# A change to a kernel

A Trainium2 kernel in Tile. Each change is traced through the code before it is run; then its result is given, and at the end why.

## The inputs

From the reference program:

~~~python
D_MODEL = 2048
BATCH = 1
SEQ = 512
DEPTH = 1
DEC_BATCH = 8
DEC_SEQ = 4
PAST_LEN = 512
PAGE_SIZE = 128
SB_HEADS = 8
SB_HEAD_DIM = 128
SB_WIDTH = SB_HEADS * SB_HEAD_DIM
SB_QBLOCK = 128
SB_SPAN_MIN = 4.0
SB_SPAN_MAX = 4096.0
GDN_HEADS = 8
GDN_KEY_DIM = 128
GDN_VAL_DIM = 128
GDN_QK_WIDTH = GDN_HEADS * GDN_KEY_DIM
GDN_V_WIDTH = GDN_HEADS * GDN_VAL_DIM
GDN_CONV = 4
GDN_CONV_CH = 2 * GDN_QK_WIDTH + GDN_V_WIDTH
GDN_CHUNK = 64
MIX_WIDTH = SB_WIDTH + GDN_V_WIDTH
N_MEM = 256
X_HEADS = 4
X_HEAD_DIM = 128
X_WIDTH = X_HEADS * X_HEAD_DIM
FFN_HIDDEN = -(-8 * D_MODEL // (3 * 256)) * 256
IN_SPLITS = (SB_WIDTH, SB_WIDTH, SB_WIDTH, GDN_QK_WIDTH, GDN_QK_WIDTH, GDN_V_WIDTH, GDN_HEADS, GDN_HEADS, GDN_V_WIDTH)
IN_WIDTH = 3 * SB_WIDTH + 2 * GDN_QK_WIDTH + 2 * GDN_V_WIDTH + 2 * GDN_HEADS
EPS = 1e-6
kernel_name = 'hybrid_stickbreak_gdeltanet_decode_step'
~~~

The reference program's inputs, by name, type and shape:

~~~text
x_prompt: float32 [1, 512, 2048]
x_sample: float32 [8, 4, 2048]
mem_prompt: float32 [1, 256, 2048]
cache_sb_k: float32 [1, 40, 128, 8, 128]
cache_sb_v: float32 [1, 40, 128, 8, 128]
page_table: int32 [8, 4]
state_gdn: float32 [1, 8, 8, 128, 128]
state_gdn_conv: float32 [1, 8, 3, 3072]
cache_mem_k: float32 [1, 8, 256, 4, 128]
cache_mem_v: float32 [1, 8, 256, 4, 128]
norm_mix_g: float32 [1, 2048]
w_in: float32 [1, 2048, 7184]
sb_q_norm_g: float32 [1, 128]
sb_k_norm_g: float32 [1, 128]
sb_logit_bias: float32 [1, 8]
gdn_conv_w: float32 [1, 4, 3072]
gdn_a_log: float32 [1, 8]
gdn_dt_bias: float32 [1, 8]
gdn_out_norm_g: float32 [1, 128]
w_out: float32 [1, 2048, 2048]
norm_x_g: float32 [1, 2048]
norm_mem_g: float32 [1, 2048]
w_xq: float32 [1, 2048, 512]
w_mk: float32 [1, 2048, 512]
w_mv: float32 [1, 2048, 512]
x_q_norm_g: float32 [1, 128]
x_k_norm_g: float32 [1, 128]
w_xo: float32 [1, 512, 2048]
norm_ffn_g: float32 [1, 2048]
w_gate_up: float32 [1, 2048, 11264]
w_down: float32 [1, 5632, 2048]
~~~

## The kernel

This version passes the check below. Parts that the changes do not touch are left out, as marked.

~~~python
import math
from contextlib import ExitStack
import concourse.bass as bass
import concourse.tile as tile
from concourse import mybir
from concourse._compat import with_exitstack
F32 = mybir.dt.float32
F32R = mybir.dt.float32r
I32 = mybir.dt.int32
AF = mybir.ActivationFunctionType
ALU = mybir.AluOpType
PSUM = bass.MemoryType.PSUM
P = 128
D = 2048
KD = D // P
NP = 512
NS = 32
T = NP + NS
HT = T // 2
# ... lines 20 to 26 left out
FFN_CHUNKS = (7, 7, 6, 6, 6, 6, 6)
# ... lines 28 to 31 left out
def first_consts(c):
# ... lines 33 to 35 left out
    def ones(name, shape, v=1.0, pool=None):
        t = (pool or c.cst).tile(shape, F32, name=name)
        nc.gpsimd.memset(t, v)
        return t
    c.sel_, c.ones_ = sel, ones
    c.ident = ones("ident", [P, P])
    sel(c.ident, [[-1, P]], 1, 0, ALU.is_equal, 0.0)
    c.ones = ones("ones", [P, P])
    c.eps = ones("eps", [P, 1], EPS)
    c.one = ones("one", [P, 1])
def build_consts(c):
    nc, pb, sel, ones = c.nc, c.pb, c.sel_, c.ones_
    c.tri = ones("tri", [P, P], pool=pb)
    sel(c.tri, [[1, P]], -1, 0, ALU.is_ge, 0.0)
    c.sfx = ones("sfx", [P, P], pool=pb)
    sel(c.sfx, [[-1, P]], 1, -1, ALU.is_ge, 0.0)
    c.cm = ones("cm", [P, P], pool=pb)
    sel(c.cm, [[1, P]], -1, -1, ALU.is_ge, 0.0)
    c.neg = ones("neg", [P, P], 0.0, pool=pb)
    sel(c.neg, [[1, P]], -1, 0, ALU.is_ge, NEG)
    c.m1 = ones("m1", [P, P], pool=pb)
    sel(c.m1, [[-1, P]], 1, -1, ALU.is_equal, 0.0)
    nc.gpsimd.memset(c.m1.rearrange("p (a b) -> p a b", b=2)[:, :, 1:2], 0.0)
    c.m1t = ones("m1t", [P, P], pool=pb)
# ... lines 60 to 62 left out
    for s in (2, 16, 32, 64):
        t = ones(f"lev{s}", [P, P], pool=pb)
# ... lines 65 to 74 left out
    c.tri4 = ones("tri4", [P, P], pool=pb)
    blk(c.tri4)
    sel(c.tri4, [[1, P]], -1, 0, ALU.is_ge, 0.0)
    c.neg4 = ones("neg4", [P, P], 0.0, pool=pb)
    blk(c.neg4, NEG)
    sel(c.neg4, [[1, P]], -1, 0, ALU.is_ge, NEG)
    c.cm4 = ones("cm4", [P, P], pool=pb)
    blk(c.cm4)
    sel(c.cm4, [[1, P]], -1, -1, ALU.is_ge, 0.0)
    c.blk4 = ones("blk4", [P, P], pool=pb)
    blk(c.blk4)
    c.sel4 = ones("sel4", [P, 32], pool=pb)
    blk(c.sel4, inner=1)
    c.selw = ones("selz", [P, 192], 0.0)
    c.selz = c.selw[:, 64:128]
    for part in range(2):
        sel(c.selz, [[-64, 2], [8, 8], [-1, 4]], 1, -56 - 4 * part, ALU.not_equal, 1.0)
    c.selv = ones("selv", [P, 64], 0.0)
    for part in range(2):
        sel(c.selv, [[-4, 4], [-32, 4], [-1, 4]], 1, -16 * part, ALU.not_equal, 1.0)
    c.id16 = ones("id16", [32, 256])
# ... lines 96 to 106 left out
def head_rows(c):
    nc = c.nc
    v = c.pb.tile([P, 3, 8], F32, name="heads")
# ... lines 110 to 126 left out
def load_cols(c, name, rows):
    nc = c.nc
    n = sum(r.shape[0] for r in rows)
    nat = c.tt("t")
    o = 0
    for r in rows:
        nc.sync.dma_start(nat[o : o + r.shape[0], 0:P], r)
        o += r.shape[0]
    ps = c.aux()
    nc.tensor.transpose(ps[:, :n], nat[:n, 0:P], c.ident[:n, :n])
    t = c.cst.tile([P, n], F32, name=name)
    nc.vector.tensor_copy(t, ps[:, :n])
    return t
def rsq(c, out, in_, scale, pw=-0.5, eps=None):
    nc = c.nc
    n = in_.shape[0]
    nc.scalar.activation(out, in_, AF.Ln, bias=c.eps[:n] if eps is None else eps, scale=scale)
    nc.scalar.activation(out, out, AF.Exp, scale=pw)
def weights(c, w, k0, nk, c0, n=P):
    nc = c.nc
    raw = c.w.tile([P, 8, P], F32, tag="wr", name="wr", bufs=4)
    nc.sync.dma_start(raw[:, :nk, :n], w[k0 * P : (k0 + nk) * P, c0 : c0 + n].rearrange("(k p) m -> p k m", p=P))
    hi = c.w.tile([P, 8, P], F32R, tag="wh", name="wh", bufs=3)
    lo = c.w.tile([P, 8, P], F32R, tag="wl", name="wl", bufs=3)
    nc.scalar.copy(hi[:, :nk, :n], raw[:, :nk, :n])
    nc.vector.tensor_sub(lo[:, :nk, :n], raw[:, :nk, :n], hi[:, :nk, :n].bitcast(F32))
    return hi, lo
def products(c, ps, w, k, act, first, last, n=P):
    wh, wl = w
    ah, al = act
    for i, (l, r) in enumerate(((wh, ah), (wh, al), (wl, ah))):
        for h in range(2):
            c.nc.tensor.matmul(
                ps[:n, h, :HT], l[:, k, :n], r[:, h * HT : (h + 1) * HT],
# ... lines 161 to 172 stand in the diff
def halves(ap):
    return ap.rearrange("p (a b) -> p a b", b=HT)
def split(c, x, g, hi=None, lo=None):
    nc = c.nc
    hi = hi or c.act.tile([P, T], F32R, tag="ah", name="ah", bufs=KD)
    lo = lo or c.act.tile([P, T], F32R, tag="al", name="al", bufs=KD)
    if g is None:
        nc.scalar.copy(hi, x)
        nc.vector.tensor_sub(lo, x, hi.bitcast(F32))
    else:
        nc.scalar.activation(hi, x, AF.Identity, scale=g)
        nc.vector.scalar_tensor_tensor(lo, x, g, hi.bitcast(F32), ALU.mult, ALU.subtract)
    return hi, lo
class Stats:
    def __init__(self, c):
        self.c, self.n = c, 0
        self.acc = c.tt("acc")
    def add(self, x):
        nc = self.c.nc
        if self.n == 0:
            nc.scalar.activation(self.acc, x, AF.Square)
        else:
            s = self.c.tt("sq")
            nc.scalar.activation(s, x, AF.Square)
            nc.vector.tensor_add(self.acc, self.acc, s)
        self.n += 1
    def rstd(self, name):
        c, nc = self.c, self.c.nc
        ps = c.mm()
        for h in range(2):
            nc.tensor.matmul(ps[:, h, :HT], c.ones, self.acc[:, h * HT : (h + 1) * HT], start=True, stop=True)
        r = c.cst.tile([P, T], F32, tag="rstd", name=name, bufs=2)
        rsq(c, halves(r), ps[:, :, :HT], 1.0 / D)
        return r
def load_x(c, wload):
    nc = c.nc
    c.xT = c.dram.tile([KD, P, T], F32, name="xT")
    c.oT = c.dram.tile([KD, P, T], F32, name="oT")
    ss = c.cst.tile([P, 5, 4], F32, name="ssx")
    nat = c.tt("gnat")
    nc.sync.dma_start(nat[:KD, 0:P], c.norm_mix.rearrange("o (m p) -> (o m) p", p=P))
    xp, xs = [], []
    for q in range(4):
        cols = slice(q * 512, (q + 1) * 512)
        xp.append([c.pb.tile([P, 512], F32, tag="b2", name="xn", bufs=7) for _ in range(4)])
        for a in range(4):
            nc.sync.dma_start(xp[q][a], c.x_prompt[0, a * P : (a + 1) * P, cols])
        xs.append(c.tt("xs"))
        nc.sync.dma_start(xs[q][:NS, :512], c.x_sample.rearrange("b s d -> (b s) d")[:, cols])
        wload(q)
    ps = c.aux()
    nc.tensor.transpose(ps[:, :KD], nat[:KD, 0:P], c.ident[:KD, :KD])
    g = c.cst.tile([P, KD], F32, name="g_mix")
    nc.vector.tensor_copy(g, ps[:, :KD])
    x = []
    for k in range(KD):
        q, kq = divmod(k, 4)
        ps = c.aux()
# ... lines 231 to 238 left out
        hi = c.act.tile([P, T], F32R, tag="ah", name="ah", bufs=KD)
        lo = c.act.tile([P, T], F32R, tag="al", name="al", bufs=KD)
        gk = g[:, k : k + 1]
        xc = xst[:, kq * NS : (kq + 1) * NS]
        nc.scalar.activation(hi[:, :NP], ps, AF.Identity, scale=gk)
        nc.vector.scalar_tensor_tensor(lo[:, :NP], ps, gk, hi[:, :NP].bitcast(F32), ALU.mult, ALU.subtract)
        nc.vector.tensor_scalar(hi[:, NP:], xc, gk, None, ALU.mult)
        nc.vector.scalar_tensor_tensor(lo[:, NP:], xc, gk, hi[:, NP:].bitcast(F32), ALU.mult, ALU.subtract)
        x.append(c.tt("xk"))
# ... lines 248 to 255 left out
        yield hi, lo
    for k in range(KD - 6, KD):
# ... lines 258 to 262 left out
    rsq(c, r[:, :5], r[:, :5], 1.0 / D)
# ... lines 264 to 267 left out
    c.rstd = c.cst.tile([P, T], F32, tag="rstd", name="rstd0", bufs=2)
    ps = c.aux()
    for a in range(4):
        nc.tensor.matmul(ps[:, a * P : (a + 1) * P], c.ones, dg[:, a * P : (a + 1) * P], start=True, stop=True)
    nc.scalar.copy(c.rstd[:, :NP], ps)
    ps = c.aux()
    nc.tensor.matmul(ps[:, :NS], c.ones[:NS], dgs[:NS], start=True, stop=True)
    nc.scalar.copy(c.rstd[:, NP:], ps[:, :NS])
def first_projections(c):
    nc = c.nc
    w = [[None, None], [None, None]]
# ... lines 279 to 285 stand in the diff
        acts.append(a)
        for i in range(2):
            products(c, ps[i], w[i][k // 8], k % 8, a, k == 0, k == KD - 1)
    return acts, ps
def evac(c, ps, out, rstd):
    c.nc.vector.tensor_mul(halves(out), ps[:, :, :HT], halves(rstd))
class Side:
    def __init__(self, active=2):
        self.hi, self.lo, self.on = [], [], []
        self.now, self.credit, self.ratio, self.active = 0.0, 0.0, 0.5, active
    def put(self, g, low=False):
        e = [g, 0.0]
        (self.lo if low else self.hi).append(e)
        return e
    def start(self, e):
        for q in (self.hi, self.lo):
            if e in q:
                q.remove(e)
                self.on.append(e)
    def step(self, e):
        try:
            v = next(e[0])
        except StopIteration:
            self.on.remove(e)
            return
        cost, lat = v if isinstance(v, tuple) else (v, 1.5)
        self.now += cost
        self.credit -= cost
        e[1] = self.now + lat
    def pick(self):
        for e in self.on:
            if e[1] <= self.now:
                return e
        q = self.hi or self.lo
        if len(self.on) < self.active and q:
            e = q[0]
            self.start(e)
            return e
    def tick(self, dense):
        self.now += dense
        if not (self.on or self.hi or self.lo):
            self.credit = 0.0
            return
        self.credit = min(self.credit + dense * self.ratio, 8.0)
        while self.credit > 0:
            e = self.pick()
            if e is None:
                break
            self.step(e)
    def finish(self, e):
        self.start(e)
        while e in self.on:
            self.step(e)
    def drain(self):
        while self.on or self.hi or self.lo:
# ... lines 341 to 351 stand in the diff
        raw.append(t)
    return raw
def sb_head(c, h, raw):
    nc = c.nc
    ss = c.small([P, 8])
    hat = []
    for i in range(2):
        ps = transposes(c, raw[i])
        sumsq(c, ps, ss[:, i * 4 :])
        r = ss[:, i * 4 : i * 4 + 4]
        rsq(c, r, r, 1.0 / P)
# ... lines 363 to 365 left out
        ps = transposes(c, nat)
        t = c.tt("hat")
        nc.scalar.activation(t[:, :NP], ps, AF.Identity, scale=(c.g_q, c.g_k)[i])
        hat.append(t)
# ... lines 370 to 374 left out
    ps = transposes(c, raw[2])
# ... lines 376 to 384 left out
        ps = c.aux()
# ... lines 386 to 392 left out
    for j in (3, 2, 1, 0):
        n = NP - j * P
        ps = c.aux()
        nc.tensor.matmul(ps[:, :n], c.sfx, sps[j][:, :n], start=True, stop=run is None)
        if run is not None:
            nc.tensor.matmul(ps[:, P:n], c.ones, run[:, : n - P], start=False, stop=True)
# ... lines 399 to 405 left out
    ps = c.aux()
# ... lines 407 to 410 left out
    nc.sync.dma_start(c.oT[h][:, :NP], o[:, :NP])
# ... lines 412 to 426 left out
def sb_sample(c, g):
    nc = c.nc
    q, k, v = (x[:, g * 4 : g * 4 + 4, :].rearrange("p h t -> p (h t)") for x in c.sbs)
    ps = c.aux()
    for i, x in enumerate((q, k)):
        sq = c.tt("sq")
        nc.vector.tensor_mul(sq[:, :P], x, x)
        nc.tensor.matmul(ps[:, i * P : (i + 1) * P], c.ones, sq[:, :P], start=True, stop=True)
    r = c.tt("r")
    rsq(c, r[:, :256], ps[:, :256], 1.0 / P)
# ... lines 437 to 439 left out
    ps = c.aux()
# ... lines 441 to 448 left out
    ps = c.aux()
# ... lines 450 to 455 left out
    ps = c.aux()
# ... lines 457 to 460 left out
    ps = c.aux()
# ... lines 462 to 471 left out
        ps = yield from sample_logits(c, q, h2 * 2, load, 2)
# ... lines 473 to 484 left out
    for p in (2, 1, 0):
        cols, nxt = slice(p * P, (p + 1) * P), slice((p + 1) * P, (p + 2) * P)
        nc.gpsimd.tensor_add(run[:, cols], run[:, nxt], sp[:, nxt])
    yield 0.1, 6.0
    ps = c.aux()
    nc.tensor.matmul(ps, c.sfx, sp[:, :512], start=True, stop=False)
    nc.tensor.matmul(ps, c.ones, run[:, :512], start=False, stop=True)
    weight(c, ls, ps, 512)
    yield 1.7, 3.0
    ps = yield from sample_values(c, ls, PAGES, lambda b, p: load_pages(c, c.cache_v, [b * PAGES + p], g * 4, 4))
    nc.vector.tensor_add(own[:, :P], own[:, :P], ps[:, :P])
    nc.sync.dma_start(c.oT[g * 4 : g * 4 + 4, :, NP:].rearrange("h p t -> p h t"), own[:, :P].rearrange("p (h t) -> p h t", h=4))
def parts(c, src, vector=True):
    nc = c.nc
    hi, lo = (c.tp("part") for _ in range(2))
    nc.scalar.copy(hi[:, :512], src)
    nc.vector.tensor_sub(lo[:, :512], src, hi[:, :512].bitcast(F32))
    return hi[:, :512], lo[:, :512]
def sample_logits(c, q, h0, load, n, ps=None, col=0):
# ... lines 504 to 519 left out
        ps = c.aux()
# ... lines 521 to 537 left out
def sample_values(c, w, n, load):
    nc = c.nc
    win = []
    for i in range(0, n, 2):
        t = c.tp("win")
# ... lines 543 to 547 left out
        win.append(t)
# ... lines 549 to 552 left out
    for half in range(2):
        o = c.tt("os")
        for b4 in range(4):
# ... lines 556 to 582 left out
def gates(c, acts, rstd):
    nc, pb = c.nc, c.pb
    ps = project(c, c.w_in, 0, 6144, acts, n=16)
    ab = c.tt("ab")
    nc.vector.tensor_mul(halves(ab)[:16], ps[:16, :, :HT], halves(rstd)[:16])
# ... lines 588 to 590 left out
    raw = pb.tile([P, 2, 34], F32, name="abraw")
    for i in range(2):
        nc.vector.tensor_copy(raw[:, i, :32].rearrange("p (a h) -> p a h", h=8), pt[:, :64].rearrange("p (a x) -> p a x", x=16)[:, :, i * 8 : i * 8 + 8])
        for g in range(2):
            nc.sync.dma_start(raw[:, i, 32 + g : 33 + g], ab[i * 8 + g * 4 : i * 8 + g * 4 + 4, NP:])
    ga, gb = raw[:, 0, :], raw[:, 1, :]
# ... lines 597 to 613 left out
    ps = c.aux()
    nc.tensor.matmul(ps[:, 0:32], c.tri, g[:, 0:32], start=True, stop=True)
    nc.tensor.matmul(ps[:, 32:34], c.tri4, g[:, 32:34], start=True, stop=True)
    nc.tensor.matmul(ps[:, 64:96], c.ones, g[:, 0:32], start=True, stop=True)
# ... lines 618 to 627 left out
    ps = c.aux()
# ... lines 629 to 642 left out
def invert16(c, gt):
# ... lines 644 to 648 left out
    def whole(x):
        return x[: P * 512].rearrange("(p x) -> p x", x=512)
    def blocks(x):
        v = x.rearrange("(b x) -> b x", b=8)[:, :8192].rearrange("b (r a i) -> b a r i", r=16, a=4)[:, :, :, :16]
        return [v[:, a] for a in range(4)]
    nc.sync.dma_start(whole(src), gt[:, :512])
    for a, x in enumerate(blocks(src)):
        nc.sync.dma_start(g[a * 8 : a * 8 + 8].rearrange("p (r i) -> p r i", r=16), x)
# ... lines 657 to 663 stand in the diff
        nc.vector.tensor_reduce(tv[:, i, :i], p3, mybir.AxisListType.X, ALU.add)
    for a, x in enumerate(blocks(dst)):
# ... lines 666 to 672 stand in the diff
    gv = v3(gt, nc_)
    def wide(m):
        return bc(m.rearrange("p (o i) -> p o i", o=1), [P, nc_, P])
    def transposed(x):
        ps = transposes(c, x, nc_)
        t = c.tt("TT")
        nc.scalar.copy(t[:, : nc_ * P], ps[:, : nc_ * P])
        return t
    if levels[0] == 16:
        tr = yield from invert16(c, gt)
        tt = transposed(tr)
    else:
        ps = transposes(c, gt, nc_)
        tr, tt = c.tt("T"), c.tt("TT")
        nc.vector.tensor_mul(v3(tr, nc_), v3(ps, nc_), wide(c.m1))
        nc.vector.tensor_sub(v3(tr, nc_), wide(c.ident), v3(tr, nc_))
        nc.gpsimd.tensor_mul(v3(tt, nc_), gv, wide(c.m1t))
        nc.gpsimd.tensor_sub(v3(tt, nc_), wide(c.ident), v3(tt, nc_))
    yield 0.12 * nc_
    for s in levels:
        trv, ttv = v3(tr, nc_), v3(tt, nc_)
        x = c.tt("X")
        xv = v3(x, nc_)
        ps = c.aux()
# ... lines 697 to 712 stand in the diff
    for a in range(n):
        c.nc.tensor.transpose(ps[:, a * P : (a + 1) * P], src[:, a * P : (a + 1) * P], c.ident)
    return ps
def sumsq(c, ps, out, n=4):
    junk = c.tt("junk")
    for a in range(n):
        c.nc.scalar.activation(junk[:, a * P : (a + 1) * P], ps[:, a * P : (a + 1) * P], AF.Square, accum_out=out[:, a : a + 1])
def col(ap, n):
# ... lines 721 to 723 left out
def gdn_scalars(c, ssq, ssk, sel, n):
# ... lines 725 to 734 left out
    rsq(c, f, ssq, 1.0)
# ... lines 736 to 739 left out
def gdn_conv(c, m, ps, rstd):
    nc = c.nc
    raw = c.tt("cr")
    nc.gpsimd.memset(raw[:, 0:3], 0.0)
    nc.vector.tensor_mul(raw[:, 3 : 3 + HT], ps[:, 0, :HT], rstd[:, :HT])
    nc.vector.tensor_mul(raw[:, 3 + HT : 3 + NP], ps[:, 1, : NP - HT], rstd[:, HT:NP])
    nc.vector.tensor_mul(
        c.raws[:, m, :, 3:7], ps[:, 1, NP - HT : HT].rearrange("p (b t) -> p b t", t=4), rstd[:, NP:].rearrange("p (b t) -> p b t", t=4)
    )
    nc.gpsimd.tensor_copy(c.convp[:, :, m], raw[:, NP : NP + 3])
    acc = c.tr("cv")[:, :NP]
    w = c.wc[:, m, :]
    nc.scalar.activation(acc, raw[:, 0:NP], AF.Identity, scale=w[:, 0:1])
    for j in range(1, 4):
# ... lines 754 to 763 stand in the diff
    q, k, v = qkv
    ss = c.small([P, 8])
    sumsq(c, transposes(c, q), ss[:, 0:4])
    psk = transposes(c, k)
    sumsq(c, psk, ss[:, 4:8])
    kn = c.tt("kn")
    nc.vector.tensor_copy(kn[:, :NP], psk)
    yield 0.9, 4.0
# ... lines 772 to 806 left out
    tt = res[0]
    st = None
    on = c.tt("on")
    so = c.small([P, 8])
    for a in range(4):
        cols = slice(a * P, (a + 1) * P)
        if st is None:
            rr = vv[:, cols]
        else:
            ps = c.aux()
            nc.tensor.matmul(ps[:, :P], k[:, cols], st, start=True, stop=True)
            r = c.tt("R")
            rr = r[:, :P]
# ... lines 820 to 832 stand in the diff
        if st is None:
            nc.vector.tensor_copy(new, pss[:, :P])
        else:
            nc.vector.scalar_tensor_tensor(new, st, at(c.gend, a), pss[:, :P], ALU.mult, ALU.add)
        pso = c.aux()
        if st is not None:
            nc.tensor.matmul(pso[:, :P], qd[:, cols], st, start=True, stop=False)
        nc.tensor.matmul(pso[:, :P], dec[:, cols], ve[:, :P], start=st is None, stop=True)
        junk = c.tt("junk")
# ... lines 842 to 848 stand in the diff
    ps = transposes(c, on)
    o = c.tt("o")
    nc.scalar.activation(o[:, :NP], ps, AF.Identity, scale=c.g_out)
    nc.sync.dma_start(c.oT[8 + h][:, :NP], o[:, :NP])
    yield 0.5
def out_norm(c, f, so, n):
    nc = c.nc
# ... lines 856 to 858 left out
    rsq(c, m, m, 1.0 / P)
    nc.vector.tensor_mul(f, f, m)
def gdn_sample(c, g):
    nc = c.nc
    qk_, v_ = c.tt("sqk"), c.tt("sv")
    for i, x in enumerate((qk_[:, 0:P], qk_[:, P : 2 * P], v_[:, 0:P])):
# ... lines 865 to 868 left out
        for j in range(4):
            w = bc(c.wc[:, m : m + 4, j : j + 1].rearrange("p m (o u) -> p m o u", u=1), [P, 4, 8, 4])
# ... lines 871 to 876 left out
    ps = c.aux()
# ... lines 878 to 895 left out
    ps = c.aux()
# ... lines 897 to 899 left out
    ps = c.aux()
# ... lines 901 to 905 left out
    tt = res[0]
# ... lines 907 to 910 left out
        for b4 in range(2):
# ... lines 912 to 922 left out
    ps = transposes(c, qk, 2)
# ... lines 924 to 929 left out
    ps = c.aux()
# ... lines 931 to 935 left out
    ps = c.aux()
    nc.tensor.matmul(ps[:, :P], dec[:, :P], ve[:, :P], start=True, stop=True)
    on = c.tt("on")
    nc.vector.tensor_add(on[:, :P], ps[:, :P], r[:, P : 2 * P])
    so = c.small([P, 2])
    nc.scalar.activation(on[:, P : 2 * P], on[:, :P], AF.Square, accum_out=so[:, 0:1])
    out_norm(c, f, so, 1)
    nc.vector.tensor_scalar(on[:, :P], on[:, :P], f, None, ALU.mult)
    ps = transposes(c, on, 1)
    o = c.tt("o")
    nc.scalar.activation(o[:, :P], ps[:, :P], AF.Identity, scale=c.g_out)
    nc.sync.dma_start(c.oT[8 + g * 4 : 12 + g * 4, :, NP:].rearrange("h p t -> p h t"), o[:, :P].rearrange("p (h t) -> p h t", h=4))
    yield 0.4
    ex = []
    for w in range(2):
# ... lines 951 to 954 left out
        ex.append(e)
    for hh in range(4):
        h = g * 4 + hh
        rows = slice(hh * 32, (hh + 1) * 32)
# ... lines 959 to 973 left out
    ps = c.aux()
# ... lines 975 to 981 left out
        ps = c.aux()
# ... lines 983 to 987 left out
def conv_history(c):
    nc = c.nc
    for q in range(6):
        nat = c.tt("hist")
        nc.sync.dma_start(nat[:24, :512], c.state_conv[0, :, :, q * 512 : (q + 1) * 512].rearrange("b s x -> (b s) x"))
        ps = c.aux()
        for a in range(4):
            nc.tensor.transpose(ps[:, a * 24 : (a + 1) * 24], nat[:24, a * P : (a + 1) * P], c.ident[:24, :24])
        nc.vector.tensor_copy(c.raws[:, q * 4 : q * 4 + 4, :, 0:3], ps[:, :96].rearrange("p (m b s) -> p m b s", m=4, s=3))
def gate_head(c, h, acts, rstd):
    ps = project(c, c.w_in, 0, 6160 + h * P, acts)
    z = c.tt("gz")
    evac(c, ps, z, rstd)
    silu(c, z, z)
    return z
def memory(c):
# ... lines 1004 to 1006 left out
    nat = [[None] * 2 for _ in range(2)]
    rr = []
    def load(i, a):
        t = c.pb.tile([P, 1024], F32, tag="b4", name="mem", bufs=6)
        nc.sync.dma_start(t, c.mem[0, a * P : (a + 1) * P, i * 1024 : (i + 1) * 1024])
        return t
    for a in range(2):
        r = c.small([P, 4])
        for i in range(2):
            t = load(i, a)
            nc.scalar.activation(t, t, AF.Square, accum_out=r[:, i : i + 1])
        nc.vector.tensor_add(r[:, 2:3], r[:, 0:1], r[:, 1:2])
        rsq(c, r[:, 3:4], r[:, 2:3], 1.0 / D)
        rr.append(r[:, 3:4])
    part = [c.tt("mpart") for _ in range(4)]
    for i in range(2):
        parts = [[xp.tile([P, 4, 256], F32R, tag="b4", name="mact", bufs=6) for _ in range(2)] for _ in range(2)]
        acts = [(parts[0][k // 4][:, k % 4, :], parts[1][k // 4][:, k % 4, :]) for k in range(8)]
        for a in range(2):
            t = load(i, a)
            nc.vector.tensor_scalar(t, t, rr[a], None, ALU.mult)
            for k4 in range(2):
                ps = transposes(c, t[:, k4 * 512 : k4 * 512 + 512])
                for kk in range(4):
                    k = k4 * 4 + kk
                    hi, lo = (x[:, a * P : (a + 1) * P] for x in acts[k])
                    g = c.g_mem[:, i * 8 + k : i * 8 + k + 1]
                    nc.scalar.activation(hi, ps[:, kk * P : (kk + 1) * P], AF.Identity, scale=g)
                    nc.vector.scalar_tensor_tensor(lo, ps[:, kk * P : (kk + 1) * P], g, hi.bitcast(F32), ALU.mult, ALU.subtract)
                yield 0.5
        for j in range(8):
            w, h = (c.w_mk, c.w_mv)[j // 4], j % 4
            ps = c.mm()
            wh, wl = weights(c, w, i * 8, 8, h * P)
            for k in range(8):
                ah, al = acts[k]
                for n, (l, r) in enumerate(((wh, ah), (wh, al), (wl, ah))):
                    nc.tensor.matmul(ps[:, 0, :256], l[:, k, :], r, start=k == 0 and n == 0, stop=k == 7 and n == 2)
            t = part[j // 2][:, (j % 2) * 256 : (j % 2) * 256 + 256]
# ... lines 1046 to 1051 left out
            if w is c.w_mk:
                ss = c.small([P, 2])
                sumsq(c, pt, ss, 2)
                rsq(c, ss, ss, 1.0 / P)
# ... lines 1056 to 1078 left out
def cross_head(c, h, q, out):
    nc = c.nc
    ps = transposes(c, q)
    ss = c.small([P, 4])
    sumsq(c, ps, ss)
    rsq(c, ss, ss, 1.0 / P)
    nat = c.tt("xqn")
    nc.vector.tensor_mul(v3(nat), v3(ps), col(ss, 4))
    yield 0.5
    ps = transposes(c, nat)
    qt = c.tt("xqt")
    nc.scalar.activation(qt[:, :NP], ps, AF.Identity, scale=c.g_xq)
    yield 0.5
    for a2 in range(2):
        ps = c.aux()
        for i in range(2):
            a = a2 * 2 + i
            nc.tensor.matmul(ps[:, i * 256 : (i + 1) * 256], qt[:, a * P : (a + 1) * P], c.mkT[:, h, :], start=True, stop=True)
        yield 0.9
        e = softmax(c, ps, 2)
        pt = c.aux()
        for i in range(2):
            for kt in range(2):
                o = (kt * 2 + i) * P
                nc.tensor.transpose(pt[:, o : o + P], e[:, i * 256 + kt * P : i * 256 + (kt + 1) * P], c.ident)
        at = c.tt("at")
        (nc.scalar.copy if a2 else nc.vector.tensor_copy)(at[:, :NP], pt)
        yield 0.5
        ps = c.aux()
        for kt in range(2):
            nc.tensor.matmul(ps[:, :256], c.mv[:, kt, h * P : (h + 1) * P], at[:, kt * 256 : kt * 256 + 256], start=kt == 0, stop=kt == 1)
        cols = slice(a2 * 256, a2 * 256 + 256)
        hi, lo = out
        nc.scalar.copy(hi[:, cols], ps[:, :256])
        nc.vector.tensor_sub(lo[:, cols], ps[:, :256], hi[:, cols].bitcast(F32))
        yield 0.9
def cross_sample(c, qs, outs):
    nc = c.nc
    f = qs.rearrange("p h t -> p (h t)")
    sq = c.tt("sq")
    nc.vector.tensor_mul(sq[:, :P], f, f)
    ps = c.aux()
    nc.tensor.matmul(ps[:, :P], c.ones, sq[:, :P], start=True, stop=True)
    r = c.tt("r")
    rsq(c, r[:, :P], ps[:, :P], 1.0 / P)
    nc.vector.scalar_tensor_tensor(f, f, c.g_xq, r[:, :P], ALU.mult, ALU.mult)
    yield 0.3
    for h2 in range(2):
        def load(b, i):
            if b % 2 == 0:
                c.xk = c.pb.tile([P, 1024], F32, tag="b4", name="xk", bufs=6)
            t = c.xk[:, b % 2 * 512 : b % 2 * 512 + 512]
            nc.sync.dma_start(
                t.rearrange("p (a h d) -> p a h d", a=2, h=2), c.cache_mk[0, b, :, h2 * 2 : h2 * 2 + 2].rearrange("(a p) h d -> p a h d", p=P)
            )
            return t
        ps = yield from sample_logits(c, f, h2 * 2, load, 1, ps if h2 else None, h2 * 256)
    z = c.tt("xz")
    nc.scalar.copy(z[:, :512], ps)
    ps = c.aux()
    for h2 in range(2):
        nc.tensor.matmul(ps[:, :256], c.selw[:, 64 - h2 * 64 :][:, :P], z[:, h2 * 256 : h2 * 256 + 256], start=h2 == 0, stop=h2 == 1)
    yield 0.9
    e = softmax(c, ps, 1)
    pt = transposes(c, e, 2)
    at = c.tt("xat")
    nc.vector.tensor_copy(at[:, :256], pt[:, :256])
    yield 0.2
    def loadv(b, i):
        if i == 0:
            c.xv = c.pb.tile([P, 1024], F32, tag="b4", name="xv", bufs=6)
            nc.sync.dma_start(c.xv.rearrange("p (a x) -> p a x", a=2), c.cache_mv[0, b].rearrange("(a p) h d -> p a (h d)", p=P))
        return c.xv[:, i * 512 : i * 512 + 512]
    pso = yield from sample_values(c, at, 2, loadv)
    for h in range(4):
        hi, lo = outs[h]
        src = pso[:, h * 32 : (h + 1) * 32]
        nc.scalar.copy(hi[:, NP:], src)
        nc.vector.tensor_sub(lo[:, NP:], src, hi[:, NP:].bitcast(F32))
def cross(c, acts, rstd, x, side):
    nc = c.nc
    outs = []
    qs = c.pb.tile([P, 4, NS], F32, name="xqs")
    for h in range(4):
        ps = project(c, c.w_xq, 0, h * P, acts)
        q = c.tt("xq")
        evac(c, ps, q, rstd)
        nc.gpsimd.tensor_copy(qs[:, h, :], q[:, NP:])
        outs.append((c.act.tile([P, T], F32R, tag="ah", name="xh", bufs=KD), c.act.tile([P, T], F32R, tag="al", name="xl", bufs=KD)))
        side.put(cross_head(c, h, q, outs[h]))
    side.put(cross_sample(c, qs, outs))
    side.drain()
    st = Stats(c)
    new = []
    for part in range(2):
        cols = slice(0, 256) if part == 0 else slice(256, T)
        n = 256 if part == 0 else T - 256
        for m in range(KD):
            ps = c.mm()
            wh, wl = weights(c, c.w_xo, 0, 4, m * P)
            for k in range(4):
                ah, al = outs[k]
                for i, (l, r) in enumerate(((wh, ah), (wh, al), (wl, ah))):
                    nc.tensor.matmul(ps[:, 0, :n], l[:, k, :], r[:, cols], start=k == 0 and i == 0, stop=k == 3 and i == 2)
            nc.vector.tensor_add(x[m][:, cols], x[m][:, cols], ps[:, 0, :n])
            if part:
                st.add(x[m])
                new.append(split(c, x[m], c.g_ffn[:, m : m + 1]))
    return new, st
def ffn(c, acts, rstd, x):
    nc = c.nc
    n0 = 0
    for ci, n in enumerate(FFN_CHUNKS):
        hid = []
        for j in range(n0, n0 + n):
            ps = project(c, c.w_gu, 0, j * P, acts)
            g = c.tt("g")
            evac(c, ps, g, rstd)
            nc.scalar.activation(g, g, AF.Silu)
            ps = project(c, c.w_gu, 0, HID + j * P, acts)
            u = c.tt("u")
            evac(c, ps, u, rstd)
            nc.vector.tensor_mul(u, u, g)
            hi = c.hp.tile([P, T], F32R, tag="hh", name="hh", bufs=max(FFN_CHUNKS))
            lo = c.hp.tile([P, T], F32R, tag="hl", name="hl", bufs=max(FFN_CHUNKS))
            hid.append(split(c, u, None, hi, lo))
        for m in range(KD):
            ps = project(c, c.w_down, n0, m * P, hid)
            nc.vector.tensor_add(halves(x[m]), halves(x[m]), ps[:, :, :HT])
            if ci == len(FFN_CHUNKS) - 1:
                store_y(c, m, x[m])
        n0 += n
def store_y(c, m, x):
    nc = c.nc
    ps = transposes(c, x)
    t = c.tt("y")
    nc.scalar.copy(t[:, :NP], ps)
    nc.sync.dma_start(c.o_y_p[0, :, m * P : (m + 1) * P].rearrange("(a p) d -> p a d", p=P), v3(t))
    ps = c.aux()
    nc.tensor.transpose(ps[:NS, :P], x[:, NP:], c.ident)
    t = c.tt("ys")
    nc.vector.tensor_copy(t[:NS, :P], ps[:NS, :P])
    nc.sync.dma_start(c.o_y_s.rearrange("b s d -> (b s) d")[:, m * P : (m + 1) * P], t[:NS, :P])
def mix_out(c, acts, side):
    nc = c.nc
# ... lines 1224 to 1230 stand in the diff
        st.add(x)
        xs.append(x)
        new.append(split(c, x, c.g_x[:, m : m + 1]))
    return xs, new, st
NAMES = ["x_prompt", "x_sample", "mem", "cache_k", "cache_v", "page_table", "state", "state_conv", "cache_mk", "cache_mv",
         "norm_mix", "w_in", "sbq", "sbk", "sbb", "conv_w", "a_log_d", "dt_bias_d", "gout", "w_out", "norm_x", "norm_mem",
         "w_xq", "w_mk", "w_mv", "xqg", "xkg", "w_xo", "norm_ffn", "w_gu", "w_down",
         "o_y_p", "o_y_s", "o_sbk_p", "o_sbv_p", "o_sbk_s", "o_sbv_s", "o_gs_p", "o_gc_p", "o_gs_s", "o_gc_s", "o_mk", "o_mv"]
@with_exitstack
def kern(ctx: ExitStack, tc: tile.TileContext, *args, stop=99):
# ... lines 1241 to 1245 left out
    for n in ("w_in", "w_out", "w_xq", "w_mk", "w_mv", "w_xo", "w_gu", "w_down"):
        setattr(c, n, getattr(c, n)[0])
    nc.scalar.preload_act_table_set("natural_log_exp_and_others")
    c.cst = ctx.enter_context(tc.tile_pool(name="cst", bufs=1))
    c.act = ctx.enter_context(tc.tile_pool(name="act", bufs=KD))
# ... lines 1251 to 1253 left out
    c.dram = ctx.enter_context(tc.tile_pool(name="dram", bufs=1, space=bass.MemoryType.DRAM))
    c.pmm = ctx.enter_context(tc.tile_pool(name="pmm", bufs=2, space=PSUM))
    c.pax = ctx.enter_context(tc.tile_pool(name="pax", bufs=4, space=PSUM))
    c.tt = lambda name: c.t.tile([P, T], F32, tag="t", name=name, bufs=c.nt)
    c.tp = lambda name: c.t.tile([P, T], F32R, tag="t", name=name, bufs=c.nt)
    c.windows = 2, lambda: c.t.tile([P, T], F32R, tag="t", name="win", bufs=c.nt)
    c.tr = lambda name: c.t.tile([P, T], F32, tag="r", name=name, bufs=6)
    c.small = lambda shape: c.sm.tile(shape, F32, tag=f"s{shape[1]}", name="sm", bufs=5)
    c.mm = lambda: c.pmm.tile([P, 2, 512], F32, tag="mm", name="mm", bufs=2)
    c.aux = lambda: c.pax.tile([P, 512], F32, tag="aux", name="aux", bufs=4)
    c.nt = 20
    side = c.side = Side()
    with tc.tile_pool(name="pb", bufs=1) as pb:
        c.pb = pb
        first_consts(c)
        acts, done = first_projections(c)
        rstd = c.rstd
        build_consts(c)
        cols = load_cols(c, "gains", [x.rearrange("o (m p) -> (o m) p", p=P) for x in (c.norm_x, c.norm_ffn, c.norm_mem, c.sbq, c.sbk, c.gout, c.xqg, c.xkg)])
        c.g_x, c.g_ffn, c.g_mem = (cols[:, i * KD : (i + 1) * KD] for i in range(3))
        c.g_q, c.g_k, c.g_out, c.g_xq, c.g_xk = (cols[:, 48 + i : 49 + i] for i in range(5))
        c.gk_row = c.cst.tile([P, P], F32, name="gk_row")
        nc.sync.dma_start(c.gk_row, c.sbk.partition_broadcast(P)[:, 0])
        c.gxk_row = c.cst.tile([P, P], F32, name="gxk_row")
        nc.sync.dma_start(c.gxk_row, c.xkg.partition_broadcast(P)[:, 0])
        head_rows(c)
        c.pages = {}
        c.pt = pb.tile([1, 32], I32, name="pt")
        nc.sync.dma_start(c.pt, c.page_table.rearrange("(o b) p -> o (b p)", o=1))
# ... lines 1283 to 1325 stand in the diff
        c.tp = lambda name: c.t.tile([P, T], F32R, tag="r", name=name, bufs=6)
        side.put(memory(c))
        x, acts, st = mix_out(c, oacts, side)
        rstd = st.rstd("rstd1")
        acts, st = cross(c, acts, rstd, x, side)
    with tc.tile_pool(name="hp", bufs=1) as hp:
        c.hp = hp
        rstd = st.rstd("rstd2")
        ffn(c, acts, rstd, x)
_INS = ['x_prompt', 'x_sample', 'mem_prompt', 'cache_sb_k', 'cache_sb_v', 'page_table', 'state_gdn', 'state_gdn_conv',
        'cache_mem_k', 'cache_mem_v', 'norm_mix_g', 'w_in', 'sb_q_norm_g', 'sb_k_norm_g', 'sb_logit_bias', 'gdn_conv_w',
        'gdn_a_log', 'gdn_dt_bias', 'gdn_out_norm_g', 'w_out', 'norm_x_g', 'norm_mem_g', 'w_xq', 'w_mk', 'w_mv',
        'x_q_norm_g', 'x_k_norm_g', 'w_xo', 'norm_ffn_g', 'w_gate_up', 'w_down']
_OUTS = [(1, 512, 2048), (8, 4, 2048), (1, 1, 512, 8, 128), (1, 1, 512, 8, 128), (1, 8, 4, 8, 128), (1, 8, 4, 8, 128),
         (1, 1, 8, 128, 128), (1, 1, 3, 3072), (1, 8, 8, 128, 128), (1, 8, 3, 3072), (1, 1, 256, 4, 128), (1, 1, 256, 4, 128)]
def kernel(**inputs):
    import numpy as _np
    import concourse.bacc as _bacc
    from concourse.bass_utils import run_bass_kernel_spmd as _run
    nc = _bacc.Bacc("TRN2", target_bir_lowering=False, num_devices=1)
    arrays, args = {}, []
    for name in _INS:
        a = _np.ascontiguousarray(inputs[name])
        arrays[f"in_{name}"] = a
        args.append(nc.dram_tensor(f"in_{name}", a.shape, mybir.dt.from_np(a.dtype), kind="ExternalInput").ap())
    for i, shape in enumerate(_OUTS):
        args.append(nc.dram_tensor(f"out_{i}", shape, F32, kind="ExternalOutput").ap())
# ... lines 1353 to 1356 left out
~~~

## The check

Each version is built for the chip and then run in the instruction-level simulator with its race detector on. The run must end, and the outputs must be finite and agree with the reference within bounds. A version can fail by a data race, a semaphore race, a deadlock, NaN or inf, wrong values, a read of memory that it has not written, or a refusal by the build. The simulator fills memory that was never written with NaN and refuses most reads of bytes that still belong to an earlier tile. Tile gives a tile its slot at its first write; tiles of one tag take their slots in the order in which the code first writes them, while other ready work may be reordered; a deadlock over slots is found when the kernel is built.

## Change 1, to the kernel above

~~~diff
--- before.py
+++ after.py
@@ -161,12 +161,12 @@
                 start=first and i == 0, stop=last and i == 2,
             )
     c.side.tick(0.68)
-def project(c, w, k0, c0, acts, n=P, step=8):
+def project(c, w, k0, c0, acts, n=P, step=8, swap=False):
     ps = c.mm()
     nk = len(acts)
     for a in range(0, nk, step):
         m = min(step, nk - a)
-        w2 = weights(c, w, k0 + a, m, c0, n)
+        w2 = weights(c, w, k0 + (nk - step - a if swap else a), m, c0, n)
         for k in range(m):
             products(c, ps, w2, k, acts[a + k], a + k == 0, a + k == nk - 1, n)
     return ps
@@ -279,7 +279,7 @@
     def wload(q):
         if q in (0, 2):
             for i in range(2):
-                w[i][q // 2] = weights(c, c.w_in, q * 4, 8, i * 1024)
+                w[i][q // 2] = weights(c, c.w_in, q * 4, 8, 3072 + i * 1024)
     ps = [c.mm() for _ in range(2)]
     acts = []
     for k, a in enumerate(load_x(c, wload)):
@@ -341,11 +341,11 @@
             e = self.pick() or min(self.on, key=lambda e: e[1])
             self.now = max(self.now, e[1])
             self.step(e)
-def sb_project(c, h, acts, rstd, done=()):
+def sb_project(c, h, acts, rstd):
     nc = c.nc
     raw = []
     for i in range(3):
-        ps = done[i] if i < len(done) else project(c, c.w_in, 0, i * 1024 + h * P, acts)
+        ps = project(c, c.w_in, 0, i * 1024 + h * P, acts)
         t = c.tr("raw")
         evac(c, ps, t, rstd)
         nc.gpsimd.tensor_copy(c.sbs[i][:, h, :], t[:, NP:])
@@ -657,7 +657,7 @@
     nc.gpsimd.tensor_copy(t, c.id16)
     nc.gpsimd.tensor_scalar(g, g, -1.0, None, ALU.mult)
     gv, tv = (x.rearrange("p (r i) -> p r i", r=16) for x in (g, t))
-    yield 0.0, 8.0
+    yield 0.0, 5.0
     for i in range(1, 16):
         p3 = prod[:, : i * i].rearrange("p (n j) -> p n j", n=i)
         nc.vector.tensor_mul(p3, tv[:, :i, :i].rearrange("p j n -> p n j"), bc(gv[:, :i, i : i + 1].rearrange("p j o -> p o j"), [32, i, i]))
@@ -666,7 +666,7 @@
         nc.sync.dma_start(x, tv[a * 8 : a * 8 + 8])
     tr = c.tt("T")
     nc.sync.dma_start(tr[:, :512], whole(dst))
-    yield 0.0, 16.0
+    yield 0.0, 12.0
     return tr
 def invert(c, gt, nc_, levels, res):
     nc = c.nc
@@ -697,16 +697,16 @@
         for a in range(nc_):
             nc.tensor.matmul(ps[:, a * P : (a + 1) * P], gv[:, a, :], trv[:, a], start=True, stop=True)
         nc.vector.tensor_mul(xv, v3(ps, nc_), wide(c.lev[s]))
-        yield 0.22 * nc_
+        yield 0.22 * nc_, 0.8
         ps = c.aux()
         for a in range(nc_):
             nc.tensor.matmul(ps[:, a * P : (a + 1) * P], xv[:, a, :], ttv[:, a], start=True, stop=True)
         second = [ap.rearrange("p c (q b s) -> p c q b s", b=2, s=s)[:, :, :, 1, :] for ap in (ttv, v3(ps, nc_))]
         nc.vector.tensor_sub(second[0], second[0], second[1])
-        yield 0.22 * nc_
+        yield 0.22 * nc_, 0.8
         if s != levels[-1]:
             tr = transposed(tt)
-            yield 0.12 * nc_
+            yield 0.12 * nc_, 0.8
     res.append(tt)
 def transposes(c, src, n=4):
     ps = c.aux()
@@ -754,10 +754,11 @@
         nc.vector.scalar_tensor_tensor(acc, raw[:, j : j + NP], w[:, j : j + 1], acc, ALU.mult, ALU.add)
     silu(c, acc, acc)
     return acc
-def gdn_project(c, h, acts, rstd):
+def gdn_project(c, h, acts, rstd, done=()):
     qkv = []
     for i in range(3):
-        qkv.append(gdn_conv(c, i * 8 + h, project(c, c.w_in, 0, 3072 + i * 1024 + h * P, acts), rstd))
+        ps = done[i] if i < len(done) else project(c, c.w_in, 0, 3072 + i * 1024 + h * P, acts)
+        qkv.append(gdn_conv(c, i * 8 + h, ps, rstd))
     return qkv
 def gdn_head(c, h, qkv):
     nc = c.nc
@@ -820,13 +821,13 @@
             e = r[:, P : P + 1]
             nc.vector.tensor_scalar(e, at(c.ecum, a), -1.0, None, ALU.mult)
             nc.vector.scalar_tensor_tensor(rr, ps[:, :P], e, vv[:, cols], ALU.mult, ALU.add)
-            yield 0.22
+            yield 0.22, 0.6
         ps = c.aux()
         nc.tensor.matmul(ps[:, :P], tt[:, cols], rr, start=True, stop=True)
         ve = c.tt("ve")
         nc.vector.tensor_scalar(ve[:, P : 2 * P], ps[:, :P], bke[:, a : a + 1], None, ALU.mult)
         nc.scalar.activation(ve[:, :P], ps[:, :P], AF.Identity, scale=br[:, a : a + 1])
-        yield 0.22
+        yield 0.22, 0.6
         pss = c.aux()
         nc.tensor.matmul(pss[:, :P], kn[:, cols], ve[:, P : 2 * P], start=True, stop=True)
         new = c.pb.tile([P, P], F32, tag="st", name="st", bufs=3)
@@ -842,7 +843,7 @@
         nc.scalar.activation(junk[:, :P], pso[:, :P], AF.Square, accum_out=so[:, a : a + 1])
         nc.vector.tensor_copy(on[:, cols], pso[:, :P])
         st = new
-        yield 0.66
+        yield 0.66, 0.5
     nc.sync.dma_start(c.o_gs_p[0, 0, h], st)
     out_norm(c, f, so, 4)
     nc.vector.tensor_mul(v3(on), v3(on), col(f, 4))
@@ -1224,7 +1225,7 @@
     st = Stats(c)
     xs, new = [], []
     for m in range(KD):
-        ps = project(c, c.w_out, 0, m * P, acts)
+        ps = project(c, c.w_out, 0, m * P, acts, swap=True)
         x = c.tt("x1")
         nc.sync.dma_start(x, c.xT[m])
         nc.vector.tensor_add(halves(x), halves(x), ps[:, :, :HT])
@@ -1283,43 +1284,36 @@
         c.sbs = [pb.tile([P, 8, NS], F32, name=f"sbs{i}") for i in range(3)]
         c.raws = pb.tile([P, 24, 8, 7], F32, name="raws")
         c.convp = pb.tile([P, 3, 24], F32, name="convp")
+        wc = load_cols(c, "convw", [c.conv_w[0].rearrange("j (m p) -> (j m) p", p=P)])
+        c.wc = wc.rearrange("p (j m) -> p m j", m=24)
+        conv_history(c)
         heads = []
         for h in range(8):
             if h > 1:
                 side.finish(heads[h - 2])
-            side.ratio = 0.4 if h < 4 else 0.6
-            raw = sb_project(c, h, acts, rstd, () if h else done)
-            heads.append(side.put(sb_head(c, h, raw)))
+            qkv = gdn_project(c, h, acts, rstd, () if h else done)
             if h == 0:
-                wc = load_cols(c, "convw", [c.conv_w[0].rearrange("j (m p) -> (j m) p", p=P)])
-                c.wc = wc.rearrange("p (j m) -> p m j", m=24)
-                conv_history(c)
-            if h % 4 == 3:
-                side.put(sb_sample(c, h // 4), True)
-        gates(c, acts, rstd)
-        for h in range(8):
-            side.finish(heads[6 + h])
-            heads.append(side.put(gdn_head(c, h, gdn_project(c, h, acts, rstd))))
+                gates(c, acts, rstd)
+            heads.append(side.put(gdn_head(c, h, qkv)))
             if h % 4 == 3:
                 side.put(gdn_sample(c, h // 4), True)
         side.put(conv_state(c), True)
-        gz = {}
-        os = []
+        for h in range(8):
+            side.finish(heads[6 + h])
+            heads.append(side.put(sb_head(c, h, sb_project(c, h, acts, rstd))))
+            if h % 4 == 3:
+                side.put(sb_sample(c, h // 4), True)
         def loado(h):
             o = c.tt("o")
             nc.sync.dma_start(o, c.oT[h])
             return o
         for h in range(8):
-            gz[h] = gate_head(c, h, acts, rstd)
-            if h == 5:
-                side.drain()
-            if h >= 5:
-                for i in list(gz):
-                    o = loado(8 + i)
-                    z = gz.pop(i)
-                    nc.vector.tensor_mul(z, z, o)
-                    os.append(z)
-        oacts = [split(c, loado(h), None) for h in range(8)] + [split(c, o, None) for o in os]
+            z = gate_head(c, h, acts, rstd)
+            o = loado(8 + h)
+            nc.vector.tensor_mul(z, z, o)
+            nc.sync.dma_start(c.oT[8 + h], z)
+        side.drain()
+        oacts = [split(c, loado(h), None) for h in (*range(8, 16), *range(8))]
     with tc.tile_pool(name="pb2", bufs=1) as pb:
         c.pb = c.xp = pb
         c.windows = 4, lambda: pb.tile([P, 1024], F32R, tag="b4", name="win", bufs=6)
~~~

### Trace

**Step 1. Inventory, in diff order.**
- `project`: new `swap`, which alters only the first weight row block of each step.
- `first_projections`: weight columns become `3072 + i * 1024`; tags wr/wh/wl.
- `sb_project`: `done` dropped.
- `invert16`, `invert`, `gdn_head`: latencies in `yield` change, cost unchanged except where made a tuple.
- `gdn_project`: gains `done`, the two mm PSUM tiles.
- `mix_out`: `swap=True`.
- Main body: conv weights and history first, GDN heads before stick-breaking heads, ratio settings removed, gate products stored to `c.oT[8 + h]`, `side.drain()` after the gate loop, `oacts` in order 8..15, 0..7.

**Step 2. The swap.** `oacts` has 16 entries, so nk = 16 and step = 8. At a = 0 the block starts at 16 - 8 - 0 = 8, and rows 8..15 of `w_out` meet acts[0..7], which are oT[8..15]. At a = 8 the block starts at 0, and rows 0..7 meet oT[0..7]. Middle case k = 3, a = 0: row block 11 and oT[11]. Last case a = 8, k = 7: row block 7 and oT[7]. Start is a + k == 0 and stop is 15, as before. Other callers use swap=False and `k0 + a`. The contraction is a permuted sum only.

**Step 3. The preloaded projections.** q = 0 loads row blocks 0..7 and q = 2 loads 8..15. Columns are 3072 (query head 0) and 4096 (key head 0). `gdn_project` at h = 0 wants 3072 + i*1024 + 0 for i = 0 and 1: equal. Value, i = 2, is projected at 5120. `done` has length 2, so `done[i] if i < len(done)` selects correctly.

**Step 4. Do the two held mm slots block anything?** The tag has bufs=2, both held until `gdn_conv` reads them. Between are `build_consts`, `load_cols`, `head_rows` and `conv_history`; of PSUM, the printed parts ask for `c.aux()` only, in another pool. At h = 0, i = 0 and 1 evacuate both; the project at i = 2 then takes a slot. `gates` comes after. No cycle in the printed lines; part of `head_rows` is left out.

**Step 5. First reads of moved names.** `c.wc` is assigned before the first `gdn_conv`. `conv_history` writes columns 0:3 of `c.raws`, and `gdn_conv` writes 3:7: disjoint bytes. The gate scalars read by `gdn_head`, such as `c.gend`, come from `gates`; the generator is only made after `gates` returned at h = 0, and nothing is queued while `gates` ticks. `gdn_sample` 0 is queued after h = 3, when its group's raws exist. `conv_state` is queued after all eight heads' `convp` writes. `sb_sample` follows four `sb_project` calls, hence `c.sbs` is filled for its group.

**Step 6. Tag "r", six slots.** Each head takes three tiles, `cv` or `raw`. At h = 2, `finish(heads[0])` precedes the next three, leaving head 1's three live. At the change-over, h = 0 finishes heads[6], leaving head 7 live; h = 1 finishes heads[7]; h = 2 finishes heads[8]; h = 7 finishes heads[13]. Never more than six printed tiles are live, so slots do not run out here.

**Step 7. Tag "t", twenty slots.** At most two side generators run through `pick`; `finish` can start one more, though heads are queued first in hi. Pairs of GDN heads, a head with a sample, and two samples were also possible earlier. The main stream previously kept up to six `gz` tiles; it now keeps one z and one o. Bodies are partly omitted, so an exact peak cannot be formed, but the gate stage's own demand falls.

**Step 8. Does the gate loop read oT[8 + h] too early?** `loado(8 + h)` reads all 544 columns. Columns :NP come from `gdn_head`; the last, heads[7], is finished at the second loop's h = 1. Columns NP: come from `gdn_sample(0)` for h 0..3 and `gdn_sample(1)` for 4..7. No `finish` names these entries, and the drain comes later. If a sample were still queued, the read would meet unwritten DRAM, and its later store would overwrite the gated value. Only the credit scheduler orders this.

**Step 9. Running the credits.** One project ticks 16 × 0.68 = 10.9; a head's three give 32.6, and ratio 0.5 grants 16.3. Printed `gdn_head` costs: four scan trips near 1.1 give 4.3; three inversion levels at 1.76 with two transposes at 0.48 give 6.2; ends and hidden yields may bring this to about 14. Slack is then about 2 per head. Stick-breaking heads formerly ran with ratio 0.4, a grant of 13 each, so slack there is probably 3 or more. Over the two loops that is around 40 units. The lo queue is FIFO: gdn_sample 0, gdn_sample 1, conv_state, then the sb samples. Once started, a sample sits early in `on`, and `pick` serves it ahead of later heads when ready. Two GDN samples at a dozen each would fit; their full costs are in omitted lines, so this closes by estimate, not proof.

**Step 10. The store back.** `nc.sync.dma_start(c.oT[8 + h], z)` follows the read of the same pool tile and precedes the reload in `oacts`; oT is a DRAM pool tile, so its read, write and reload are tracked and semaphored. The Trainium skill's DMA page says that a queue alone does not order such a pair and that a completion wait does; the generated wait supplies it. Pending sb samples write oT[0..7], other rows. `side.drain()` precedes loading those.

**Step 11. Remaining items.** Latency tuples feed only `e[1]` and alter trace order, not data dependencies. New operands are SBUF to DRAM F32 DMAs of [128, 544], same dtype, legal on sync. `split` writes 16 hi and 16 lo tiles after the last gate project has read the old acts. Space barely changes.

**Step 12. Weighing.** Swap, slots, preloaded columns and moved names close. The riskiest access is `loado(8 + h)` before the drain; it rests on `q = self.hi or self.lo` with FIFO order and a full stick-breaking loop between. The estimate favours both GDN samples being finished. The forecast is a pass, with a read of unwritten oT columns as the main alternative.

Verdict before the run: it passes the check (chance of passing: 73 in 100).

### Result

The version deadlocked.

~~~text
DeadlockException: Deadlock detected!
Tile sq_15683 (needed by I-15684, InstActivation from kernel.py::196) is waiting for a slot of tag 't' of pool 't' (bufs=20); all of that tag's slots are held by acc_13563, mpart_14906, mpart_14907, mpart_14908, mpart_14909, x1_13673, x1_13790, x1_13909, x1_14028, x1_14147, x1_14266, x1_14385, x1_14504, x1_14623, x1_14742, x1_14861, x1_15131, x1_15314, x1_15497, x1_15680.
Tile xk_16996 (needed by I-16997, InstDMACopy from kernel.py::1132) is waiting for a slot of tag 'b4' of pool 'pb2' (bufs=6); all of that tag's slots are held by mact_15722, mact_15723, mact_15724, mact_15725, win_16975, win_16985.
Tile wh_16053 (needed by I-16055, InstTensorCopy from kernel.py::151) is waiting for a slot of tag 'wh' (without tag= or offset=, a tile's tag is its name) of pool 'w' (bufs=3); all of that tag's slots are held by wh_15913, wh_15956, wh_16016.
Tile wr_16257 (needed by I-16258, InstDMACopy from kernel.py::148) is waiting for a slot of tag 'wr' (without tag= or offset=, a tile's tag is its name) of pool 'w' (bufs=4); all of that tag's slots are held by wr_16051, wr_16123, wr_16154, wr_16226.
If the tiles on a line above must be live at the same time, raise bufs= for their tag or give some of them another tag.
  line 1347, in kernel: with tile.TileContext(nc) as tc:
~~~

## Trying a fix

All twenty slots of tag 't' are held: one acc, four mpart and fifteen x1, so the sq of the fifteenth `mix_out` pass (m = 14) has none. acc and all x1 outlive that loop, so `memory` must be done with its parts by then. It is late: x1 numbers rise by 116 to 119 up to x1_14861, the eleventh, and only then come mpart_14906 to mpart_14909. `drain` and `finish` subtract costs in `step` without limit. Formerly `side.drain()` at h == 5 was followed by two gate projects, whose ticks found the queues empty and set credit to 0.0. The change drains after the last gate, so the debt reaches `side.put(memory(c))`; eleven projects at 10.88 × 0.5 repay about 60. The removed ratio line also left 0.6 for this stage. Both belong at the put.

~~~diff
--- before.py
+++ after.py
@@ -1319,4 +1319,5 @@
         c.windows = 4, lambda: pb.tile([P, 1024], F32R, tag="b4", name="win", bufs=6)
         c.tp = lambda name: c.t.tile([P, T], F32R, tag="r", name=name, bufs=6)
+        side.credit, side.ratio = 0.0, 0.6
         side.put(memory(c))
         x, acts, st = mix_out(c, oacts, side)
~~~

With zero credit and ratio 0.6, `memory` gets the same grants against the same sixteen projects as in the passing kernel, so its four parts should be released before the late x1 tiles. The xk, wh and wr waits should be consequences of that stall. No tile is added. The main remaining risk is step 8: the build stopped before any run, so a `gdn_sample` still pending at `loado(8 + h)` would only show now. The large sb samples are likelier to be the work left. Chance of passing: 80 in 100.

The patched version passed the check.

The run confirms that the stage fits once `memory` starts without debt and at 0.6; it was not run on a chip, and neither setting was tested alone. The build's fault is cured, at the price of one ratio line returning. "116 to 119" is false: the steps are 117 to 119. That `memory` is done with its four parts in time was a guess when the try was made: the lines after its products, where the parts are last used, are partly left out. Pool `t` still relies on credit. Step 8's read also passed, yet only credit orders it; a `finish` on both `gdn_sample` entries would mend that.

## Why change 1 failed

The rule is that a tag's long-lived tiles plus the next one asked for must fit its `bufs`, or an earlier holder must end first. It comes from `bufs=c.nt` and `c.nt = 20`. `mix_out` and the parts of `memory` together exceed that, so the kernel depends on when `memory` ends. Before the change, the ticks on an empty queue after the drain, and a ratio of 0.6, protected these lines.

On a chip. The build stops while the instructions are being ordered, so no program exists and nothing reaches a chip.

The trace in hindsight. No step visited `memory` running beside `mix_out`. Step 7 stopped at "the gate stage's own demand falls", although the sixteen `x1`, `acc` and four `mpart` are all printed. Step 12 then says that slots close, which is false: step 7 had formed no peak for tag 't'. Step 9 worked with `credit` yet never followed it through the moved `side.drain()` into `put(memory(c))`.

Other slips: step 1 says the costs are unchanged "except where made a tuple", but the tuples keep the cost too (`0.22 * nc_` becomes `0.22 * nc_, 0.8`) and replace only the default latency of 1.5. Step 7 counts six kept `gz` tiles, but with `os` eight were held. Step 9 gives the old grant as 13 per head, true only for h < 4; at 0.6 it was 19.6. Its scan sum is 0.88 + 3 × 1.10 = 4.18, not 4.3, and `invert` also has the opening `yield 0.12 * nc_`.

Step 8's early read of `oT[8 + h]` was its main alternative. The first build stopped before any read ran. The patched version leaves that gate loop alone and passed, so both GDN samples had written their columns of `oT` by then, as step 9 guessed; its unit costs were not tested. It is still an order that credit gives and no line demands.

To carry over. When a drain of a credit-scheduled side queue moves, carry the credit into the next `put`, then add up the long-lived tiles of each shared tag in the stage that follows, with the side work starting as late as that credit allows.
